# A change to a kernel

A Trainium2 kernel in raw Bass. Each change is traced through the code before it is run; then its result is given, and at the end why.

## The inputs

From the reference program:

~~~python
D_MODEL = 1024
BATCH = 1
SEQ = 512
DEPTH = 1
HEAD_DIM = 64
NSA_HEADS = 8
NSA_KV_GROUPS = 2
NSA_HPG = NSA_HEADS // NSA_KV_GROUPS
CMP_BLOCK = 32
CMP_STRIDE = 16
CMP_HIDDEN = 256
SEL_BLOCK = 64
SEL_TOPK = 16
NSA_WINDOW = 512
Q_BLOCK = 128
FORCE_SCORE = 1e6
DIL_GROUPS = ((128, 1), (512, 4), (2048, 16))
DIL_HPG = 4
DIL_HEADS = DIL_HPG * len(DIL_GROUPS)
DIL_BLOCK = 128
D_FF = -(-8 * D_MODEL // (3 * 256)) * 256
NSA_Q = NSA_HEADS * HEAD_DIM
NSA_KV = 3 * 2 * NSA_KV_GROUPS * HEAD_DIM
NSA_GATE = NSA_HEADS * 3
DIL_QKV = 3 * DIL_HEADS * HEAD_DIM
MERGE_GATE = 2 * D_MODEL
IN_SPLITS = tuple(int(c) for c in np.cumsum([NSA_Q, NSA_KV, NSA_GATE, DIL_QKV]))
D_IN = NSA_Q + NSA_KV + NSA_GATE + DIL_QKV + MERGE_GATE
NSA_OUT = NSA_HEADS * HEAD_DIM
DIL_OUT = DIL_HPG * HEAD_DIM
N_ALIBI = NSA_HEADS + DIL_HEADS
EPS = 1e-6
NEG_INF = -1e30
TINY = 1e-30
kernel_name = "hybrid_nsa_dilated_alibi_trunk"
_drawn_inputs = setup_inputs
def setup_inputs(seed: int = 0) -> dict:
    key = jax.random.key(seed)
    ks = jax.random.split(key, 16)
    def nrm(k, shape, fan):
        return jax.random.normal(k, shape, jnp.float32) * (fan ** -0.5)
    def gain(k, shape):
        return 1.0 + 0.01 * jax.random.normal(k, shape, jnp.float32)
    return {
        "x": jax.random.normal(ks[0], (BATCH, SEQ, D_MODEL), jnp.float32),
        "norm_mix": gain(ks[1], (DEPTH, D_MODEL)),
        "w_in": nrm(ks[2], (DEPTH, D_MODEL, D_IN), D_MODEL),
        "pe_k": 0.1 * jax.random.normal(ks[3], (DEPTH, CMP_BLOCK, HEAD_DIM), jnp.float32),
        "pe_v": 0.1 * jax.random.normal(ks[4], (DEPTH, CMP_BLOCK, HEAD_DIM), jnp.float32),
        "w_ck1": nrm(ks[5], (DEPTH, CMP_BLOCK * HEAD_DIM, CMP_HIDDEN), CMP_BLOCK * HEAD_DIM),
        "w_ck2": nrm(ks[6], (DEPTH, CMP_HIDDEN, HEAD_DIM), CMP_HIDDEN),
        "w_cv1": nrm(ks[7], (DEPTH, CMP_BLOCK * HEAD_DIM, CMP_HIDDEN), CMP_BLOCK * HEAD_DIM),
        "w_cv2": nrm(ks[8], (DEPTH, CMP_HIDDEN, HEAD_DIM), CMP_HIDDEN),
        "w_up_nsa": nrm(ks[9], (DEPTH, NSA_OUT, D_MODEL), NSA_OUT),
        "w_up_dil": nrm(ks[10], (DEPTH, DIL_OUT, D_MODEL), DIL_OUT),
        "w_out": nrm(ks[11], (DEPTH, D_MODEL, D_MODEL), D_MODEL),
        "norm_ffn": gain(ks[12], (DEPTH, D_MODEL)),
        "w_ffn_in": nrm(ks[13], (DEPTH, D_MODEL, 2 * D_FF), D_MODEL),
        "w_ffn_out": nrm(ks[14], (DEPTH, D_FF, D_MODEL), D_FF),
        "norm_final": gain(ks[15], (D_MODEL,)),
    }
def setup_inputs(seed=0):
    import zlib
    import numpy as np
    out = dict(_drawn_inputs(seed))
    spreads = {}
    factors = {'norm_mix': 8.0, 'pe_k': 8.0, 'pe_v': 10.514, 'norm_ffn': 33.077, 'norm_final': 32.717}
    for name, (base, spread) in spreads.items():
        noise = np.random.default_rng([zlib.crc32(name.encode()), seed]).standard_normal(out[name].shape)
        drawn = base * np.exp(spread * noise) if base else spread * noise
        out[name] = __import__('jax').numpy.asarray(drawn.astype(out[name].dtype))
    for name, factor in factors.items():
        out[name] = (out[name] * factor).astype(out[name].dtype)
    return out
~~~

## The kernel

This version passes the check below. Parts that the changes do not touch are left out, as marked.

~~~python
from contextlib import ExitStack
import concourse.bass as bass
from concourse import mybir
F32 = mybir.dt.float32
F32R = mybir.dt.float32r
I32 = mybir.dt.int32
ALU = mybir.AluOpType
ACT = mybir.ActivationFunctionType
AX = mybir.AxisListType
P = 128
D = 1024
S = 512
KC = D // P
TT = S // P
HD = 64
NH = 8
# ... lines 17 to 26 left out
QSCALE = HD ** -0.5
SLOPE = [2.0 ** (-8.0 * k / 20) for k in range(1, 21)]
SLOPE_DIL = [SLOPE[0:4], SLOPE[4:8], SLOPE[16:20]]
SLOPE_NSA = SLOPE[8:16]
# ... lines 31 to 33 left out
U_CMP, U_QB, U_KB, U_VB, U_QA, U_KA, U_VA, U_GM, U_UP, U_WO, U_IN, U_OUT = 0, 1, 4, 7, 10, 12, 13, 14, 22, 26, 30, 52
# ... lines 35 to 39 left out
Q_OFF = [0, 128, 384, 768]
# ... lines 41 to 52 left out
def schedule():
# ... lines 54 to 91 left out
    for n in range(2 * NH):
# ... lines 93 to 97 left out
        if n % 2 == 0 and n < 2 * NH - 2:
# ... lines 99 to 134 left out
def trunk(nc, x, norm_mix, w_in, pe_k, pe_v, w_ck1, w_ck2, w_cv1, w_cv2, w_up_nsa, w_up_dil,
          w_out, norm_ffn, w_ffn_in, w_ffn_out, norm_final, out, scratch):
    with ExitStack() as ctx:
        def sem(name):
            return ctx.enter_context(nc.semaphore(name))
        def at(name, shape, offset, dt=F32):
            return nc.alloc_sbuf_tensor_at(name, [P, *shape], dt, offset=offset)
        A = BASE
        E = A + 32768
# ... lines 144 to 147 left out
        G = Dd + 36864
        H = G + 4 * 4400
# ... lines 150 to 167 left out
        nbias = at("nsa_bias", [2, S], H + 14464)
# ... lines 169 to 173 left out
        sp = [at("probs0", [1280], E), at("probs1", [1280], E + 8192)]
        cbias = at("cmp_bias", [TT, NH, CMP], H + 4096)
# ... lines 176 to 178 left out
        dist = at("dist", [S], G + 512, I32)
        cmask = at("cmask", [S], G + 2560)
# ... lines 181 to 195 left out
        gate = at("gate", [TT, NH * 3], G + 15552)
        st = at("st", [4, 8], G + 15936)
        ust = at("ust", [2, 4, TT], G + 16064)
# ... lines 199 to 205 left out
        rrow = at("rrow", [S], H + 12288)
        rdiag = at("r_diag", [TT, P], H + 8192)
        ones = at("ones", [P], G + 17024)
        rhalf = at("rhalf", [2, TT], H + 14368)
        ctmp = at("cmp_tmp", [2, S], Fo)
        ya = at("ya", [4, S], H)
        yb = at("yb", [2, S], H + 8192)
        sc = at("cmp_p", [TT, NH, CMP], H)
        th = at("tanh_h", [4 * 2 * CMP], H + 4096)
        mhi, mlo = nhi, nlo
        x2 = at("x2", [TT, D], C)
        hhi, hlo = (at(f"h_{k}", [KC, S], Dd + o, F32R) for k, o in (("hi", 0), ("lo", 16384)))
        mt = at("merge_tmp", [2, 3, S], Fo - 2048)
        actt = at("act_t", [FT, S], A)
        ahi, alo = (at(f"a_{k}", [2, 2, S], A + 45056 + o, F32R) for k, o in (("hi", 0), ("lo", 8192)))
        tg = at("tanh_g", [2, S], A + 61440)
        tm = at("gate_mul", [2, S], A + 65536)
        gfin = at("gfin", [D], G + 512)
        sq = at("square", [D], H)
        gs = at("gate_scaled", [2, S], H + 4096)
        xg = at("xg", [TT, D], Dd)
        ps = [ctx.enter_context(nc.psum_tensor(f"bank{i}", [P, 512], F32)) for i in range(8)]
        x_in = [sem(f"x_in{i}") for i in range(TT)]
        rows_in, w2_in, gfin_in, x2_in = sem("rows_in"), sem("w2_in"), sem("gfin_in"), sem("x2_in")
        wck_in = [sem("wck_k_in"), sem("wck_v_in")]
        raw_full = [sem("raw_full0"), sem("raw_full1")]
        hi_done, lo_done, w_used = sem("hi_done"), sem("lo_done"), sem("w_used")
        pool_step, consts_ready = sem("pool_step"), sem("consts_ready")
        dve_step = sem("dve_step")
        rows_turned, cvec_ready = sem("rows_turned"), sem("cvec_ready")
        ss_ready, n_turned, n_hi, n_lo = (sem(k) for k in ("ss_ready", "n_turned", "n_hi", "n_lo"))
        first_raw, first_hi, first_lo = (sem(k) for k in ("first_raw", "first_hi", "first_lo"))
        r_ready, rdiag_ready, r_spread, rrow_ready, ones_ready = (
            sem(k) for k in ("r_ready", "rdiag_ready", "r_spread", "rrow_ready", "ones_ready"))
        cmp_tile_evac, rhalf_ready = sem("cmp_tile_evac"), sem("rhalf_ready")
        tile_ready, tile_evac_act, tile_evac_dve = (sem(k) for k in ("tile_ready", "tile_evac_act", "tile_evac_dve"))
        gm_tanh = sem("gm_tanh")
        cmp_tile_ready, blk_zeroed, blk_same, blk_cross, h_ready, h_tanh, hs_ready = (
            sem(k) for k in ("cmp_tile_ready", "blk_zeroed", "blk_same", "blk_cross", "h_ready",
                              "h_tanh", "hs_ready"))
        kv_ready, kv_evac = sem("kv_ready"), sem("kv_evac")
        v_rows_out = [sem("v_rows1_out"), sem("v_rows2_out")]
        v_rows_in = [sem("v_rows1_in"), sem("v_rows2_in")]
        ds_ready, ds_max, ds_exp, dstat_out, dstat_in, de_sub, de_exp, dw_ready, dw_out, dw_in = (
            sem(k) for k in ("ds_ready", "ds_max", "ds_exp", "dstat_out", "dstat_in", "de_sub", "de_exp",
                             "dw_ready", "dw_out", "dw_in"))
        dp_ready, dt_ready, dt_evac_act, dt_evac_dve, do_ready, do_evac = (
            sem(k) for k in ("dp_ready", "dt_ready", "dt_evac_act", "dt_evac_dve", "do_ready", "do_evac"))
# ... lines 254 to 259 stand in the diff
            sem(k) for k in ("s_ready", "s_max", "s_exp", "p_ready", "t_ready", "t_hi", "t_lo",
                             "o_ready", "y_half", "y_evac"))
        q_hi, q_lo, k_hi, k_lo, v_hi, v_lo = (sem(k) for k in ("q_hi", "q_lo", "k_hi", "k_lo", "v_hi", "v_lo"))
        y_hi, y_lo = sem("y_hi"), sem("y_lo")
        ab_ready, m_sum, m_hi, m_lo = (sem(k) for k in ("ab_ready", "m_sum", "m_hi", "m_lo"))
        wo_ready, x2_sum, x2_ss, h_turned, h_hi, h_lo = (
            sem(k) for k in ("wo_ready", "x2_sum", "x2_ss", "h_turned", "h_hi", "h_lo"))
        gu_ready, g_scaled, gu_tanh, gt_mul, gu_free = (
            sem(k) for k in ("gu_ready", "g_scaled", "gu_tanh", "gt_mul", "gu_free"))
        a_hi, a_lo, fo_ready, x3_sum, x3_ss, fin_ready, out_done = (
            sem(k) for k in ("a_hi", "a_lo", "fo_ready", "x3_sum", "x3_ss", "fin_ready", "out_done"))
        xg_ready, r3_ready, last_ready = (sem(k) for k in ("xg_ready", "r3_ready", "last_ready"))
        def slot_view(ring, u, k, n):
            return ring[u % 2][:, 0:k * n].rearrange("p (k n) -> p k n", k=k)
        def unit_used(u):
            if u == U_CMP:
                return cmp_tile_ready, 2
            if u < U_UP:
                return tile_ready, LAST_TILE[u] - 1
            if u < U_WO:
                return ab_ready, 2 * (u - U_UP) + 2
            if u < U_IN - 1:
                return w_used, u - U_WO + 1
            return wo_ready, 2 * TT
        def rows_of(g):
            return slice(HD * g, HD * g + HD)
        def v_columns(b, g):
            return va[:, :, 128 * b + HD * g:128 * b + HD * g + HD]
        v_rows = [nc.dram_tensor(f"v_rows{g}", (S, 256), F32, kind="Internal").ap() for g in (1, 2)]
        def blk_part(eng, a, g, s):
            rows = slice(HD * s, HD * s + HD)
            src = ctmp[HD * g:HD * g + HD, a, :].rearrange("p (s q c) -> p s q c", s=2, q=8)[:, s]
            code = cvec[rows, 16 + PP * a:32 + PP * a].rearrange("p (b q) -> p b q", q=8)
            for b in range(2):
                ins = eng.tensor_tensor(
                    blk[a][rows, 8 * b:8 * b + 8, g, 0:31], src[:, :, b:b + 31],
                    code[:, b, :].unsqueeze(2).to_broadcast([HD, 8, 31]), ALU.add)
            return ins
        block = ctx.enter_context(nc.Block())
        @block.sync
        def _(sp_):
            w_in_v = w_in[0].rearrange("(k p) n -> p k n", p=P)
            def load(u):
                if u >= 2:
                    sp_.wait_ge(lo_done, u - 1)
                full = raw_full[u % 2]
                if u < U_UP:
                    dst = slot_view(raw, u, KC, VA_N if u == U_VA else 256)
# ... lines 308 to 376 left out
            sp_.wait_ge(o_ready, 16)
# ... lines 378 to 404 left out
                    sp_.wait_ge(fin_ready, t + 1)
                else:
                    sp_.wait_ge(last_ready, 1)
                sp_.dma_start(out[0, P * t:P * t + P, :], xg[:, t, :]).then_inc(out_done, 16)
            sp_.wait_ge(out_done, 16 * TT)
        @block.gpsimd
        def _(pool):
            steps = [0]
            def link(ins):
                steps[0] += 1
                ins.then_inc(pool_step, 1)
                pool.wait_ge(pool_step, steps[0])
            link(pool.memset(ident[:], 0.0))
            pool.affine_select(out=ident[:], in_=ident[:], compare_op=ALU.not_equal, fill=1.0, base=0,
                               pattern=[[-1, P]], channel_multiplier=1).then_inc(consts_ready, 1)
            pool.iota(dist[:], [[-1, S]], base=384, channel_multiplier=1).then_inc(consts_ready, 1)
            link(pool.memset(cmask[:], 0.0))
            link(pool.affine_select(out=cmask[:], in_=cmask[:], compare_op=ALU.is_ge, fill=NEG, base=384,
                                    pattern=[[-1, S]], channel_multiplier=1))
            pool.affine_select(out=mask0[:], in_=cmask[:, 256:512], compare_op=ALU.is_ge, fill=NEG, base=0,
                               pattern=[[1, 256]], channel_multiplier=-1).then_inc(consts_ready, 1)
            pool.iota(distc[:], [[P, TT], [-16, CMP]], base=-31, channel_multiplier=1).then_inc(consts_ready, 1)
            link(pool.memset(maskc[:], 0.0))
            pool.affine_select(out=maskc[:], in_=maskc[:], compare_op=ALU.is_ge, fill=NEG, base=-31,
                               pattern=[[P, TT], [-16, CMP]], channel_multiplier=1).then_inc(consts_ready, 1)
            pool.memset(ones[:], 1.0).then_inc(ones_ready, 1)
            pool.wait_ge(n_turned, KC)
            pool.memset(blk[0][:], 0.0).then_inc(blk_zeroed, 1)
            pool.memset(blk[1][:], 0.0).then_inc(blk_zeroed, 1)
            pool.wait_ge(blk_zeroed, 2)
            for a in range(2):
                pool.wait_ge(cmp_tile_evac, a + 1)
                for g in range(2):
                    ins = blk_part(pool, a, g, g)
                ins.then_inc(blk_same, 1)
            def stack_vc(g):
                for r in range(4):
                    rows = slice(CMP * r, CMP * r + CMP)
                    ins = pool.tensor_copy(vcst[rows, r, HD:2 * HD], vc[rows, g, :])
                ins.then_inc(vc_hi, 1)
                pool.wait_ge(vc_hi, g + 1)
                for r in range(4):
                    rows = slice(CMP * r, CMP * r + CMP)
                    ins = pool.tensor_tensor(vcst[rows, r, 0:HD], vc[rows, g, :],
                                             vcst[rows, r, HD:2 * HD].bitcast(F32), ALU.subtract)
                ins.then_inc(vc_ready, 1)
            pool.wait_ge(cbias_ready, 1)
            pool.wait_ge(kv_evac, 2)
# ... lines 453 to 460 stand in the diff
                                   ALU.subtract).then_inc(m_lo, 1)
            pool.wait_ge(gfin_in, 16)
            pool.wait_ge(h_lo, 2 * TT)
            for t in range(3):
                pool.wait_ge(x3_sum, 2 * t + 2)
                pool.tensor_tensor(xg[:, t, :], x2[:, t, :], gfin[:], ALU.mult).then_inc(xg_ready, 1)
        @block.scalar
        def _(act):
            def split_hi(u):
                act.wait_ge(raw_full[u % 2], raw_count(u))
                if u >= 2:
                    act.wait_ge(*unit_used(u - 2))
                n = unit_parts(u)[1]
                act.copy(whi[u % 2][:, 0:n], raw[u % 2][:, 0:n]).then_inc(hi_done, 1)
            for row, src in ((0, norm_mix[0]), (8, norm_ffn[0])):
                act.dma_start(crows[row:row + 8, :], src.rearrange("(a b) -> a b", b=P)).then_inc(rows_in, 16)
            for row, src in ((16, pe_k), (32, pe_v)):
                act.dma_start(crows[row:row + PP, :],
                              src[0].rearrange("(a two) d -> a (two d)", two=2)).then_inc(rows_in, 16)
            act.wait_ge(first_raw, 16)
            act.copy(whi[0][:, 0:1024], raw[0][:, 0:1024]).then_inc(first_hi, 1)
            for t in range(TT):
                act.wait_ge(x_in[t], 16)
                if t >= 2:
                    act.wait_ge(ss_ready, t - 1)
                act.activation(xsq[:, t % 2, :], xs[:, t, :], ACT.Square,
                               accum_out=st[:, 0, t:t + 1]).then_inc(ss_ready, 1)
            act.wait_ge(cvec_ready, 1)
            def turned_hi(k):
                act.wait_ge(n_turned, k + 1)
                act.activation(nhi[:, k, :], ps[k % 4][:], ACT.Copy, scale=cvec[:, k:k + 1]).then_inc(n_hi, 1)
            for k in range(5):
                turned_hi(k)
            act.wait_ge(raw_full[0], 16)
            act.copy(whi[0][:, 1024:2048], raw[0][:, 1024:2048]).then_inc(hi_done, 1)
            for k in range(5, KC):
                turned_hi(k)
            def tile(n):
                u, a = TILES[n]
                if a == 0:
                    split_hi(u + 1)
                if u == U_CMP:
                    return
                b = ps[TILE_BANK[n]]
                if u >= U_GM:
                    act.wait_ge(tile_evac_dve, evac_count(n))
                    f = 2 * (u - U_GM) + a
                    act.activation(gm[:, f, :], gm[:, f, :], ACT.Tanh, scale=0.5).then_inc(gm_tanh, 1)
                elif by_act(n):
# ... lines 510 to 512 left out
                    if u == U_VA:
                        act.activation(gate[:, a, :], b[:, 256:VA_N], ACT.Tanh, scale=rhalf[:, 0, a:a + 1]).then_inc(gate_tanh, 1)
# ... lines 515 to 517 left out
                    act.activation(dst, b[:, 0:256], ACT.Copy, scale=st[:, 3, a:a + 1]).then_inc(tile_evac_act, 1)
            def cmp_hidden():
                act.wait_ge(h_ready, 1)
                act.activation(th[:], ps[2][:, 0:256], ACT.Tanh, scale=0.5).then_inc(h_tanh, 1)
            def exps(buf, cuts, bias, sums, done):
                for i, (a, b) in enumerate(cuts):
                    ins = act.activation(buf[:, a:b], buf[:, a:b], ACT.Exp, scale=-1.0, bias=bias[i], accum_out=sums[i])
                ins.then_inc(done, 1)
            def nsa_exps(n):
                act.wait_ge(s_max, n + 1)
                exps(sp[n % 2], [(Q_OFF[i], Q_OFF[i] + P * (i + 1)) for i in range(TT)],
                     [ust[:, n % 2, 0, i:i + 1] for i in range(TT)],
                     [ust[:, n % 2, 1, i:i + 1] for i in range(TT)], s_exp)
# ... lines 531 to 541 left out
            for job, n in SCHEDULE:
# ... lines 543 to 582 left out
                elif job == "split_v":
                    if n >= 2:
                        act.wait_ge(o_ready, 5 + n)
# ... lines 586 to 590 left out
                elif job == "turn":
                    if n:
                        act.wait_ge(o_ready, n)
# ... lines 594 to 602 left out
                elif job == "out" and n % 2:
                    act.wait_ge(o_ready, n + 1)
# ... lines 605 to 616 left out
            for t in range(TT):
                for half in range(2):
                    act.wait_ge(h_turned, 2 * t + half + 1)
                    for k in range(4 * half, 4 * half + 4):
                        ins = act.activation(hhi[:, k, P * t:P * t + P], ps[2 * t + half][:, P * (k % 4):P * (k % 4) + P],
                                             ACT.Copy, scale=cvec[:, 8 + k:9 + k])
# ... lines 623 to 633 left out
            def tanh_gate(i, s):
                act.wait_ge(g_scaled, i * 2 + (s + 1))
                act.wait_ge(gt_mul, i * 2 + (s + 1))
                act.activation(tg[:, s, :], gs[:, s, :], ACT.Tanh, scale=0.5).then_inc(gu_tanh, 1)
# ... lines 638 to 659 left out
            def final_scale(t):
                act.wait_ge(xg_ready, t + 1)
                act.wait_ge(r3_ready, t // 2 + 1)
                act.activation(xg[:, t, :], xg[:, t, :], ACT.Copy, scale=st[:, 3, t:t + 1]).then_inc(fin_ready, 1)
# ... lines 664 to 671 left out
        def _(dve):
            steps = [0]
            def link(ins):
                steps[0] += 1
                ins.then_inc(dve_step, 1)
                dve.wait_ge(dve_step, steps[0])
# ... lines 678 to 682 left out
            def rsqrt(ss, v, y, t1, done=None):
                link(dve.tensor_scalar(v, ss, 1.0 / D, EPS, ALU.mult, ALU.add))
                link(dve.tensor_scalar(t1.bitcast(I32), v.bitcast(I32), 1, None, ALU.logical_shift_right))
                link(dve.tensor_scalar(y.bitcast(I32), t1.bitcast(I32), -1.0, float(0x5F3759DF), ALU.mult, ALU.add))
                for step in range(3):
                    link(dve.tensor_tensor(t1, y, y, ALU.mult))
                    link(dve.scalar_tensor_tensor(out=t1, in0=t1, scalar=-0.5, in1=v, op0=ALU.mult, op1=ALU.mult))
                    last = dve.scalar_tensor_tensor(out=y, in0=t1, scalar=1.5, in1=y, op0=ALU.add, op1=ALU.mult)
# ... lines 691 to 693 left out
                    else:
                        link(last)
            def r_diagonal(norm):
                ins = dve.tensor_tensor(rdiag[:], ident[:].unsqueeze(1).to_broadcast([P, TT, P]),
                                        st[:, 3, 0:4].unsqueeze(2).to_broadcast([P, TT, P]), ALU.mult)
                ins.then_inc(rdiag_ready, 1)
            def spread_r(norm, bank):
                dve.wait_ge(r_spread, norm + 1)
                dve.tensor_copy(rrow[:], ps[bank][:]).then_inc(rrow_ready, 1)
                dve.wait_ge(rrow_ready, norm + 1)
            dve.wait_ge(rows_turned, 1)
            dve.tensor_copy(cvec[:], ps[4][:, 0:48]).then_inc(cvec_ready, 1)
            dve.wait_ge(cvec_ready, 1)
            dve.wait_ge(first_hi, 1)
            dve.tensor_tensor(wlo[0][:, 0:1024], raw[0][:, 0:1024], whi[0][:, 0:1024].bitcast(F32),
                              ALU.subtract).then_inc(first_lo, 1)
            for k in range(KC):
                dve.wait_ge(n_hi, k + 1)
                dve.scalar_tensor_tensor(out=nlo[:, k, :], in0=ps[k % 4][:], scalar=cvec[:, k:k + 1],
                                         in1=nhi[:, k, :].bitcast(F32), op0=ALU.mult, op1=ALU.subtract).then_inc(n_lo, 1)
                if k == 4:
                    dve.wait_ge(hi_done, 1)
                    dve.tensor_tensor(wlo[0][:, 1024:2048], raw[0][:, 1024:2048], whi[0][:, 1024:2048].bitcast(F32),
                                      ALU.subtract).then_inc(lo_done, 1)
            dve.wait_ge(ss_ready, TT)
            rsqrt(st[:, 0, 0:4], st[:, 0, 4:8], st[:, 3, 0:4], st[:, 3, 4:8], (r_ready, 1))
            dve.wait_ge(consts_ready, 1)
            r_diagonal(0)
            dve.tensor_scalar(rhalf[:, 0, :], st[:, 3, 0:4], 0.5, None, ALU.mult).then_inc(rhalf_ready, 1)
            def turned_lo(lo, hi, bank, gain, t, half, done):
                for k in range(4 * half, 4 * half + 4):
                    ins = dve.scalar_tensor_tensor(
                        out=lo[:, k, P * t:P * t + P], in0=bank[:, P * (k % 4):P * (k % 4) + P],
                        scalar=gain[:, k:k + 1], in1=hi[:, k, P * t:P * t + P].bitcast(F32),
                        op0=ALU.mult, op1=ALU.subtract)
                ins.then_inc(done, 1)
            def dil_bias():
                dve.wait_ge(consts_ready, 5)
                m2i = mask2[:].bitcast(I32)
                link(dve.tensor_scalar(m2i, dist[:, 384:512], 3, None, ALU.bitwise_and))
                link(dve.tensor_scalar(mask2[:], m2i, 0.0, NEG, ALU.is_gt, ALU.mult))
                link(dve.tensor_tensor(mask2[:], mask2[:], cmask[:, 384:512], ALU.add))
                for h in range(4):
                    for g, (a, b, mask) in enumerate(((0, 256, mask0[:]), (256, 384, cmask[:, 384:512]), (384, 512, mask2[:]))):
                        ins = dve.scalar_tensor_tensor(
                            out=dbias[:, h, a:b], in0=dist[:, 512 - (b - a):512],
                            scalar=-SLOPE_DIL[g][h] * min(DIL[g], 4), in1=mask, op0=ALU.mult, op1=ALU.add)
                link(ins)
            def cmp_bias():
                for h in range(NH):
# ... lines 744 to 752 stand in the diff
                    split_lo(u + 1)
                if u == U_CMP:
                    if a == 0:
                        spread_r(0, 0)
                    dve.wait_ge(cmp_tile_ready, a + 1)
                    dst = ctmp[:, a, :].rearrange("p (s q c) -> p c q s", s=2, q=8)
                    src, row = (v.rearrange("p (c q s) -> p c q s", q=8, s=2) for v in (ps[4 + a][:], rrow[:]))
                    dve.tensor_tensor(dst, src, row, ALU.mult).then_inc(cmp_tile_evac, 1)
                elif u == U_VA:
                    dve.wait_ge(gate_tanh, a + 1)
                    dve.tensor_scalar(gate[:, a, :], gate[:, a, :], 0.5, 0.5, ALU.mult, ALU.add).then_inc(gate_ready, 1)
                elif not by_act(n):
                    dve.wait_ge(tile_ready, n - 1)
                    src, row = ps[TILE_BANK[n]][:], rrow[:]
                    if u < U_VB:
                        g = (u - U_QB) % 3
                        dst = (qb if u < U_KB else kb)[:, 2 * g + a, :]
                        if g:
                            dst = dst.rearrange("p (r t) -> p r t", r=4)
                            src, row = (v.rearrange("p (t r) -> p r t", r=4) for v in (src, row))
                    elif u < U_KA:
                        dst = qa[:, 2 * (u - U_QA) + a, :]
                    elif u == U_KA:
                        if a == 0:
                            dve.wait_ge(v_rows_in[0], 16)
                        dst = ka[:, a, :]
                    else:
                        dst = gm[:, 2 * (u - U_GM) + a, :]
                    scale = QSCALE if u < U_KB or U_QA <= u < U_KA else 1.0
                    dve.scalar_tensor_tensor(out=dst, in0=src, scalar=scale, in1=row,
                                             op0=ALU.mult, op1=ALU.mult).then_inc(tile_evac_dve, 1)
                    if u == U_QB:
                        if a == 0:
                            dve.wait_ge(blk_zeroed, 2)
                            dve.wait_ge(cmp_tile_evac, 2)
                        for g in range(2):
                            ins = blk_part(dve, a, g, 1 - g)
                        ins.then_inc(blk_cross, 1)
            def cmp_hidden():
                dve.wait_ge(h_tanh, 1)
                dve.scalar_tensor_tensor(out=hs[:].rearrange("p a b -> p (a b)"), in0=th[:], scalar=1.0,
                                         in1=ps[2][:, 0:256], op0=ALU.add, op1=ALU.mult).then_inc(hs_ready, 1)
                dil_bias()
            def cmp_kv():
                link(dve.memset(kc[:], 0.0))
                dve.wait_ge(kv_ready, 1)
                for g in range(2):
                    rows, cols = slice(HD * g, HD * g + HD), slice(CMP * g, CMP * g + CMP)
                    ins = dve.tensor_scalar(kc[rows, cols], ps[3][rows, cols], 0.5, None, ALU.mult)
                ins.then_inc(kv_evac, 1)
# ... lines 803 to 810 stand in the diff
                h = 2 * (n // 6) + hh
                dve.wait_ge(ds_ready, n + 1)
                if n >= 6:
                    dve.wait_ge(dt_ready, 2 * (n - 6) + 2)
                for i in range(TT):
                    a, b = dil_cuts(g)[i]
                    bank, c = B_PLACE[i] if g == 0 else (0, P * i)
                    base = (0, 256, 384)[g]
                    end = base + (256 if g == 0 else P)
                    ins = dve.tensor_tensor_reduce(
                        dp[:, hh, a:b], ps[bank][:, c:c + b - a], dbias[:, h, end - (b - a):end], -1.0, -NEG,
                        ALU.add, ALU.min, dm[:, g, i, hh:hh + 1])
                ins.then_inc(ds_max, 1)
            def dil_merge(half):
                dve.wait_ge(ds_exp, 6 * half + 6)
                dve.wait_ge(dstat_in, 32 * half + 32)
                stat = [dm[:, 0, :, :], tok[:, :, 0, :], tok[:, :, 1, :]]
                link(dve.tensor_tensor(dmx[:, 0], stat[0][:, :, 0:2], stat[1][:, :, 0:2], ALU.min))
                link(dve.tensor_tensor(dmx[:, 1], stat[2][:, :, 0:2], dmx[:, 0], ALU.min))
                for g in range(NG):
                    ins = dve.tensor_tensor(de[:, g], dmx[:, 1], stat[g][:, :, 0:2], ALU.subtract)
                ins.then_inc(de_sub, 1)
                dve.wait_ge(de_exp, half + 1)
                for g in range(NG):
                    link(dve.tensor_tensor(dz[:, g], stat[g][:, :, 2:4], de[:, g], ALU.mult))
                link(dve.tensor_tensor(dmx[:, 0], dz[:, 0], dz[:, 1], ALU.add))
                link(dve.tensor_tensor(dmx[:, 1], dz[:, 2], dmx[:, 0], ALU.add))
                link(dve.reciprocal(dmx[:, 2], dmx[:, 1]))
                if half:
                    dve.wait_ge(dw_out, 32)
                for g in range(NG):
                    ins = dve.tensor_tensor(dw[:, g], de[:, g], dmx[:, 2], ALU.mult)
                ins.then_inc(dw_ready, 1)
                dil_scale(6 * half)
                dil_scale(6 * half + 1)
            def dil_scale(n):
                m = n % 6
                g, hh = m // 2, m % 2
                if m == 0:
                    dve.wait_ge(dw_ready, n // 6 + 1)
                if m == 2:
                    dve.wait_ge(dw_in, 32 * (n // 6) + 32)
                for i, (a, b) in enumerate(dil_cuts(g)):
                    w = dw[:, 0, i, hh:hh + 1] if g == 0 else dwl[:, g - 1, i, hh:hh + 1]
                    ins = dve.tensor_scalar(dp[:, hh, a:b], dp[:, hh, a:b], w, None, ALU.mult)
                ins.then_inc(dp_ready, 1)
            def dil_turn(n):
                if 1 <= n % 6 < 5:
# ... lines 859 to 864 left out
            def dil_out(n):
# ... lines 866 to 873 left out
                else:
                    dve.wait_ge(do_evac, n - 1)
                    yv = y.rearrange("p (t r) -> p r t", r=4)
                    dve.tensor_tensor(yv, o.rearrange("p (r t) -> p r t", r=4), yv, ALU.add).then_inc(do_evac, 1)
            def cmp_scores():
                dve.wait_ge(cs_ready, 1)
                dve.wait_ge(cbias_ready, 1)
                for i in range(TT):
                    dst, bias = (v[:, i].rearrange("p (g j) n -> p j g n", g=2) for v in (sc, cbias))
                    src = ps[i // 2][:, 256 * (i % 2):256 * (i % 2) + 256].rearrange("p (j g n) -> p j g n", j=4, g=2)
                    ins = dve.tensor_tensor(dst, src, bias, ALU.add)
                ins.then_inc(cs_added, 1)
                dve.wait_ge(cs_added, 1)
                s3 = sc[:].rearrange("p i h n -> p (i h) n")
                link(dve.tensor_reduce(cst[:, 0], s3, AX.X, ALU.max))
                link(dve.tensor_scalar(cst[:, 0], cst[:, 0], NEG / 10, None, ALU.max))
                dve.tensor_tensor(s3, s3, cst[:, 0].unsqueeze(2).to_broadcast([P, 32, CMP]),
                                  ALU.subtract).then_inc(cs_sub, 1)
            def cmp_scale():
                s3 = sc[:].rearrange("p i h n -> p (i h) n")
                dve.wait_ge(cs_exp, 1)
                link(dve.tensor_reduce(cst[:, 1], s3, AX.X, ALU.add))
                link(dve.tensor_scalar(cst[:, 1], cst[:, 1], TINY, None, ALU.max))
                link(dve.reciprocal(cst[:, 0], cst[:, 1]))
                dve.wait_ge(gate_ready, TT)
                c0 = cst[:, 0].rearrange("p (i h) -> p i h", i=TT)
                g0 = gate[:].rearrange("p i (h b) -> p i h b", b=3)
                link(dve.tensor_tensor(cst[:, 1].rearrange("p (i h) -> p i h", i=TT), c0, g0[:, :, :, 0], ALU.mult))
                dve.tensor_tensor(s3, s3, cst[:, 1].unsqueeze(2).to_broadcast([P, 32, CMP]),
                                  ALU.mult).then_inc(cp_ready, 1)
            def cmp_turn():
                for g in range(2):
                    dve.wait_ge(pc_hi_ready, g + 1)
                    dve.tensor_tensor(pclo[g][:], ps[g][:], pchi[g][:].bitcast(F32), ALU.subtract).then_inc(pc_lo_ready, 1)
            def split_q(h):
                rows, others = rows_of(h // 4), rows_of(1 - h // 4)
                dve.wait_ge(q_hi, h + 1)
                dve.tensor_tensor(qst[h % 2][others, :], qa[rows, h % 4, :], qst[h % 2][rows, :].bitcast(F32),
                                  ALU.subtract).then_inc(q_lo, 1)
            def split_k(m):
                rows = rows_of(m // 2)
                dve.wait_ge(k_hi, m + 1)
                for half in range(2):
                    ins = dve.tensor_tensor(kst[rows_of(half), m % 2, 1, :], ka[rows, m % 2, :],
                                            kst[rows, m % 2, 0, :].bitcast(F32), ALU.subtract)
                ins.then_inc(k_lo, 1)
            def split_v(m):
                v = vst[m % 2]
                dve.wait_ge(v_hi, m + 1)
                dve.tensor_tensor(v[:, :, 0:HD], v_columns(m % 2, m // 2), v[:, :, HD:2 * HD].bitcast(F32),
                                  ALU.subtract).then_inc(v_lo, 1)
            def scores(n):
                dve.wait_ge(s_ready, n + 1)
                if n == 0:
# ... lines 928 to 933 stand in the diff
                    ins = dve.tensor_tensor_reduce(
# ... lines 935 to 949 stand in the diff
                    dve.tensor_tensor(ptlo[:, a:b], ps[3 + k][:, 0:b - a], pthi[:, a:b].bitcast(F32),
                                      ALU.subtract).then_inc(t_lo, 1)
            def head_out(h):
                dve.wait_ge(y_half, h + 1)
                dve.tensor_tensor(ya[rows_of(h // 4), h % 4, :], ps[6][0:HD, :], ytmp[0:HD, :], ALU.add).then_inc(y_evac, 1)
            def y_split_lo(part):
                for k in ((0, 1), (2,))[part]:
                    a, b, src = ((4, 6, yb[:]), (0, 3, ya[:, 0:3, :]), (3, 4, ya[:, 3:4, :]))[k]
                    dve.wait_ge(y_hi, k + 1)
                    dve.tensor_tensor(ylo[:, a:b, :], src, yhi[:, a:b, :].bitcast(F32), ALU.subtract).then_inc(y_lo, 1)
            for job, n in SCHEDULE:
                if job == "tile":
                    tile(n)
                elif job == "cmp_hidden":
                    cmp_hidden()
                elif job == "cmp_kv":
                    cmp_kv()
                elif job == "dil_scores":
                    dil_scores(n)
                elif job == "dil_merge":
                    dil_merge(n)
                elif job == "dil_turn":
                    dil_turn(n)
                elif job == "dil_out":
                    dil_out(n)
                elif job == "cmp_scale":
                    cmp_scale()
                elif job == "cmp_turn":
                    cmp_turn()
                elif job == "cmp_scores":
                    cmp_scores()
# ... lines 981 to 999 stand in the diff
                    split_k(n)
                elif job == "split_v":
                    split_v(n)
            for f in range(KC):
                if f % 2 == 0:
                    split_lo(U_UP + f // 2 + 1)
                dve.wait_ge(ab_ready, f + 1)
                if f == 0:
                    dve.wait_ge(gm_tanh, 2 * KC)
                if f >= 2:
                    dve.wait_ge(m_hi, f - 1)
                    dve.wait_ge(m_lo, f - 1)
                for k in range(2):
                    ins = dve.scalar_tensor_tensor(out=mt[:, f % 2, k, :], in0=gm[:, 8 * k + f, :], scalar=1.0,
                                                   in1=ps[2 * (f % 2) + k][:], op0=ALU.add, op1=ALU.mult)
                link(ins)
                dve.tensor_tensor(mt[:, f % 2, 2, :], mt[:, f % 2, 0, :], mt[:, f % 2, 1, :], ALU.add).then_inc(m_sum, 1)
            for u in range(U_WO + 1, U_IN + 1):
                split_lo(u)
            dve.sem_inc(gt_mul, 2)
            dve.sem_inc(gu_free, 2)
            dve.sem_inc(gu_tanh, 2)
            dve.wait_ge(x2_in, 16 * TT)
            def residual(t, factor, ready, done):
                for half in range(2):
                    dve.wait_ge(ready, 2 * t + half + 1)
                    q = x2[:, t, 512 * half:512 * half + 512]
                    dve.scalar_tensor_tensor(out=q, in0=ps[2 * t + half][:], scalar=factor, in1=q,
                                             op0=ALU.mult, op1=ALU.add).then_inc(done, 1)
            def h_low(t):
                for half in range(2):
                    dve.wait_ge(h_hi, 2 * t + half + 1)
                    turned_lo(hlo, hhi, ps[2 * t + half], cvec[:, 8:16], t, half, h_lo)
            for t in range(TT):
                residual(t, 0.5, wo_ready, x2_sum)
                if t:
                    h_low(t - 1)
            h_low(TT - 1)
            dve.wait_ge(x2_ss, TT)
            rsqrt(st[:, 1, 0:4], st[:, 1, 4:8], st[:, 3, 0:4], st[:, 3, 4:8], (r_ready, 2))
            r_diagonal(1)
            link(dve.tensor_scalar(rhalf[:, 1, :], st[:, 3, 0:4], 0.5, None, ALU.mult))
            def ffn_in_lo(i, s):
                o = 1 - s
                dve.wait_ge(hi_done, i * 2 + (U_IN + 2 + s))
                dve.tensor_tensor(wlo[o][:, 0:2048], raw[o][:, 0:2048], whi[o][:, 0:2048].bitcast(F32),
                                  ALU.subtract).then_inc(lo_done, 1)
            def ffn_in_act(i, s):
                dve.wait_ge(gu_ready, i * 2 + (s + 2))
                dve.wait_ge(gu_tanh, i * 2 + (s + 1))
                dve.tensor_tensor(gs[:, s, :], ps[2 * s][:], rrow[:], ALU.mult).then_inc(g_scaled, 1)
                dve.wait_ge(gu_tanh, i * 2 + (s + 3))
                dve.wait_ge(gu_free, i * 2 + (s + 1))
                dve.scalar_tensor_tensor(out=tm[:, s, :], in0=tg[:, s, :], scalar=1.0, in1=gs[:, s, :],
                                         op0=ALU.add, op1=ALU.mult).then_inc(gt_mul, 1)
                dve.wait_ge(gt_mul, i * 2 + (s + 3))
                dve.tensor_tensor(actt[:, i * 2 + s, :], ps[2 * s + 1][:], tm[:, s, :],
                                  ALU.mult).then_inc(gu_free, 1)
# ... lines 1058 to 1085 left out
            for pair in range(2):
                for t in (2 * pair, 2 * pair + 1):
                    residual(t, rhalf[:, 1, t:t + 1], fo_ready, x3_sum)
                if pair:
                    dve.wait_ge(x3_sum, 2 * TT)
                    link(dve.tensor_tensor(xg[:, t, :], x2[:, t, :], gfin[:], ALU.mult))
# ... lines 1092 to 1095 left out
            dve.tensor_scalar(xg[:, 3, :], xg[:, 3, :], st[:, 3, 3:4], None, ALU.mult).then_inc(last_ready, 1)
        @block.tensor
        def _(pe):
# ... lines 1099 to 1246 left out
            def scores(n):
# ... lines 1248 to 1250 left out
                else:
                    pe.wait_ge(s_max, n)
# ... lines 1253 to 1261 left out
            def turn(n):
                pe.wait_ge(p_ready, n + 1)
# ... lines 1264 to 1267 left out
                for js in ((0,), (1, 3), (2,)):
                    for j in js:
                        bank, c = K_PLACE[j]
                        for i in range(j, TT):
                            a = Q_OFF[i] + P * j
                            ins = pe.transpose(ps[bank][:, c + P * (i - j):c + P * (i - j) + P],
                                               sp[n % 2][:, a:a + P], ident[:])
                    ins.then_inc(t_ready, 1)
            def out_(n):
# ... lines 1277 to 1279 left out
                if b == 0:
# ... lines 1281 to 1284 left out
                    pe.wait_ge(vc_ready, g + 1)
# ... lines 1286 to 1293 left out
                ins.then_inc(o_ready, 1)
# ... lines 1295 to 1444 left out
~~~

## The check

Each version is built for the chip and then run in the instruction-level simulator with its race detector on. The run must end, and the outputs must be finite and agree with the reference within bounds. A version can fail by a data race, a semaphore race, a deadlock, NaN or inf, wrong values, a read of memory that it has not written, or a refusal by the build. The simulator fills memory that was never written with NaN and refuses most reads of bytes that still belong to an earlier tile. The race detector takes semaphore waits and drains, with what follows from them, as order. Queue order serves between TensorE's matmuls and transposes, except in the row-tile case below; on another engine it does not order a compute instruction's write after an earlier compute instruction's read, whatever the distance. It also counts as data races, when nothing orders them, two engines on one PSUM bank and 32-partition quadrant, reads included; two matmuls from different row tiles of one tiling mode into one bank and quadrant; and two Pool instructions in which different Q7 cores both read or both write the same 16 partitions, the cores being counted from each operand's start partition. A wait on an engine's compute instruction covers its earlier compute instructions. Most reads of SBUF or PSUM bytes last written under another tensor's name are refused, padding included.

## Change 1, to the kernel above

~~~diff
--- before.py
+++ after.py
@@ -254,6 +254,7 @@
         cs_ready, cs_added, cs_sub, cs_exp, cp_ready, ct_ready, pc_hi_ready, pc_lo_ready = (
             sem(k) for k in ("cs_ready", "cs_added", "cs_sub", "cs_exp", "cp_ready", "ct_ready",
                              "pc_hi_ready", "pc_lo_ready"))
+        pw_ready, nbias_part, nbias_ready = (sem(k) for k in ("pw_ready", "nbias_part", "nbias_ready"))
         cbias_ready, vc_zeroed, vc_hi, vc_ready = (sem(k) for k in ("cbias_ready", "vc_zeroed", "vc_hi", "vc_ready"))
         gate_tanh, gate_ready = sem("gate_tanh"), sem("gate_ready")
         s_ready, s_max, s_exp, p_ready, t_ready, t_hi, t_lo, o_ready, y_half, y_evac = (
@@ -453,8 +454,30 @@
             pool.memset(vcst[:].bitcast(F32), 0.0).then_inc(vc_zeroed, 1)
             pool.wait_ge(vc_zeroed, 1)
             stack_vc(0)
-            pool.wait_ge(o_ready, 7)
-            stack_vc(1)
+            pool.wait_ge(vc_ready, 1)
+            def nsa_bias(h):
+                if h >= 2:
+                    pool.wait_ge(s_max, 2 * h - 2)
+                pool.tensor_scalar(nbias[:, h % 2, :], dist[:], -SLOPE_NSA[h], 1.0, ALU.mult, ALU.mult).then_inc(nbias_part, 1)
+                pool.wait_ge(nbias_part, h + 1)
+                pool.tensor_tensor(nbias[:, h % 2, :], nbias[:, h % 2, :], cmask[:], ALU.add).then_inc(nbias_ready, 1)
+            def scale(n):
+                pool.wait_ge(pw_ready, n + 1)
+                for i in range(TT):
+                    q = sp[n % 2][:, Q_OFF[i]:Q_OFF[i] + P * (i + 1)]
+                    ins = pool.tensor_scalar(q, q, ust[:, n % 2, 3, i:i + 1], 1.0, ALU.mult, ALU.mult)
+                ins.then_inc(p_ready, 1)
+            nsa_bias(0)
+            nsa_bias(1)
+            for n in range(2 * NH):
+                scale(n)
+                if n == 8:
+                    pool.wait_ge(p_ready, n + 1)
+                    pool.wait_ge(o_ready, 7)
+                    stack_vc(1)
+                    pool.wait_ge(vc_ready, 2)
+                if n % 2 and n < 2 * NH - 4:
+                    nsa_bias(n // 2 + 2)
             for f in range(KC):
                 pool.wait_ge(m_hi, f + 1)
                 pool.tensor_tensor(mlo[:, f, :], mt[:, f % 2, 2, :], mhi[:, f, :].bitcast(F32),
@@ -744,9 +767,6 @@
                     ins = dve.scalar_tensor_tensor(out=cbias[:, :, h, :], in0=distc[:], scalar=-SLOPE_NSA[h],
                                                    in1=maskc[:], op0=ALU.mult, op1=ALU.add)
                 ins.then_inc(cbias_ready, 1)
-            def nsa_bias(h):
-                link(dve.scalar_tensor_tensor(out=nbias[:, h % 2, :], in0=dist[:], scalar=-SLOPE_NSA[h],
-                                              in1=cmask[:], op0=ALU.mult, op1=ALU.add))
             def tile(n):
                 u, a = TILES[n]
                 if a == 0:
@@ -803,8 +823,6 @@
                 dve.wait_ge(kv_ready, 2)
                 dve.tensor_scalar(vc[:], ps[2][:, 128:256].rearrange("p (g d) -> p g d", g=2), 0.5, None, ALU.mult).then_inc(kv_evac, 1)
                 cmp_bias()
-                nsa_bias(0)
-                nsa_bias(1)
             def dil_scores(n):
                 m = n % 6
                 g, hh = m // 2, m % 2
@@ -928,6 +946,8 @@
                     dve.wait_ge(dt_ready, 24)
                 if n >= 2:
                     dve.wait_ge(t_ready, 3 * (n - 1))
+                if n % 2 == 0:
+                    dve.wait_ge(nbias_ready, n // 2 + 1)
                 for i in range(TT):
                     bank, c = S_PLACE[i]
                     w = P * (i + 1)
@@ -935,15 +955,14 @@
                         sp[n % 2][:, Q_OFF[i]:Q_OFF[i] + w], ps[bank][:, c:c + w], nbias[:, n // 2 % 2, 384 - P * i:512],
                         -1.0, -NEG, ALU.add, ALU.min, ust[:, n % 2, 0, i:i + 1])
                 ins.then_inc(s_max, 1)
-            def scale(n):
+            def pass_weights(n):
                 h, b = n // 2, n % 2
                 dve.wait_ge(s_exp, n + 1)
+                if n >= 2:
+                    dve.wait_ge(p_ready, n - 1)
                 link(dve.reciprocal(ust[:, n % 2, 2, :], ust[:, n % 2, 1, :]))
-                link(dve.tensor_tensor(ust[:, n % 2, 3, :], ust[:, n % 2, 2, :], gate[:, :, 3 * h + 1 + b], ALU.mult))
-                for i in range(TT):
-                    q = sp[n % 2][:, Q_OFF[i]:Q_OFF[i] + P * (i + 1)]
-                    ins = dve.tensor_scalar(q, q, ust[:, n % 2, 3, i:i + 1], None, ALU.mult)
-                ins.then_inc(p_ready, 1)
+                dve.tensor_tensor(ust[:, n % 2, 3, :], ust[:, n % 2, 2, :], gate[:, :, 3 * h + 1 + b],
+                                  ALU.mult).then_inc(pw_ready, 1)
             def turn(n):
                 for k, (a, b) in enumerate(T_CUTS):
                     dve.wait_ge(t_hi, 3 * n + k + 1)
@@ -981,19 +1000,17 @@
                 elif job == "scores":
                     scores(n)
                     if n == 0:
-                        scale(0)
+                        pass_weights(0)
                 elif job == "turn":
                     turn(n)
                     if n < 15:
-                        scale(n + 1)
+                        pass_weights(n + 1)
                     else:
                         y_split_lo(0)
                 elif job == "out" and n % 2:
                     head_out(n // 2)
                     if n == 15:
                         y_split_lo(1)
-                    elif n < 12:
-                        nsa_bias(n // 2 + 2)
                 elif job == "split_q":
                     split_q(n)
                 elif job == "split_k":
~~~

### Trace

1. The diff, hunk by hunk.
- Hunk 1: adds semaphores `pw_ready`, `nbias_part`, `nbias_ready`.
- Hunk 2: Pool gains `nsa_bias` (writes `nbias`, reads `dist`, `cmask`) and `scale` (in place on `sp[n % 2]`, pointer scalar `ust[:, n % 2, 3, i]`, increments `p_ready`). `stack_vc(1)` moves behind `scale(8)`.
- Hunks 3 and 4: remove the DVE `nsa_bias` and its calls in `cmp_kv`.
- Hunk 5: DVE `scores(n)` waits `nbias_ready >= n // 2 + 1` for even n.
- Hunk 6: DVE `scale` becomes `pass_weights`, which writes `ust[:, n % 2, 2:4]` and increments `pw_ready`.
- Hunk 7: renames the calls and drops the DVE `nsa_bias(n // 2 + 2)` after `head_out`.

2. Operand legality. `nbias`, `dist`, `cmask`, `sp` and `ust` are all SBUF tensors on 128 partitions from partition 0. The Trainium skill, "GPSIMD Engine Reference", states that GpSimd has no PSUM port; none of these operands needs one. Whether the builder accepts an I32 input (`dist`) with an F32 output, or a pointer scalar, on a Pool `tensor_scalar`, the Trainium skill does not say. This stays as residual risk.

3. Inputs of Pool `nsa_bias(0)`. `dist` comes from a Pool `iota` and `cmask` from a linked Pool `affine_select`. `link` waits on `pool_step`, and a wait on an engine's compute instruction covers its earlier compute instructions, so the `iota` is covered too. DVE only reads these two in the printed lines.

4. Does the first `nbias` write land on live bytes? `nbias` spans H+14464 to H+18560. `rrow` is H+12288 to H+14336 and `rhalf` is H+14368 to H+14400, both below it. Before `nsa_bias(0)` Pool has passed `pool.wait_ge(cbias_ready, 1)`. That count comes from the last instruction of `cmp_bias()`, directly after which the old DVE `nsa_bias(0)` stood. Pool therefore inherits everything DVE had waited on at that point, plus completion of all earlier DVE work. The allocations in lines 144 to 195 are partly left out, so other tenants of these bytes cannot be listed.

5. `nbias` slot reuse. `scores(n)` reads slot `n // 2 % 2`.
- The calls are h = 0 and 1 before the loop. Then odd n below 12 (1, 3, ..., 11) gives h = 2, 3, ..., 7. That is eight biases in order, so `nbias_part` and `nbias_ready` both reach h + 1 after bias h.
- h = 2 overwrites slot 0, last read by `scores(0)` and `scores(1)`. It waits `s_max >= 2`, which `scores(1)` raises. h = 5 (slot 1, readers n = 6, 7) waits for 8. h = 7 (slot 1, readers n = 10, 11) waits for 12. Each value equals the last reader plus one.
- The write and the in-place add are separated by `pool.wait_ge(nbias_part, h + 1)`.
- Readers: n = 0 waits 1, n = 4 waits 3 (h = 2), n = 14 waits 8 (h = 7). Odd n follows on the same queue behind the wait of n − 1, for the same h.
- Pool's own earlier add on the slot (bias h − 2) precedes the `nbias_part` wait of bias h − 1, which covers it.

6. Bias values. The old form was `dist * -slope + cmask`. The new form is `dist * -slope * 1.0`, then `+ cmask`. The arithmetic is the same in fp32.

7. `scale(n)` against ACT and DVE. Pool waits `pw_ready >= n + 1`. That increment sits on the DVE multiply that writes `ust[:, n % 2, 3, :]`, issued after `dve.wait_ge(s_exp, n + 1)`. The exps into `sp[n % 2]` and the scalar are both complete. The four slices are 0:128, 128:384, 384:768 and 768:1280, which are disjoint. `p_ready` rides on the last, and PE keeps `pe.wait_ge(p_ready, n + 1)`.

8. Does `pass_weights(n)` overwrite a scalar that Pool still reads? Row 3 of slot `n % 2` was read by `scale(n − 2)`, which brings `p_ready` to n − 1. `dve.wait_ge(p_ready, n - 1)` matches this: n = 2 waits 1, n = 15 waits 14. Row 2 was read by the DVE multiply of n − 2, which `scale(n − 2)` waited on through `pw_ready`, so the same wait closes that too.

9. What went with the removed `link` calls? The old `link` on the multiply also ordered DVE's reads of `gate` and `ust` row 2. The ACT `accum_out` into row 1 for n + 2 waits `s_max >= n + 3`, a later DVE instruction, so the reciprocal's read is covered. `scores(n + 2)` rewrites `sp[n % 2]` after `t_ready >= 3 * (n + 1)`, the transposes of `turn(n)`, which follow `p_ready >= n + 1`. The chain now passes through Pool and still holds.

10. `stack_vc(1)` neighbours. It waits `p_ready >= 9` before, `o_ready >= 7` for the readers of `vcst`, and `vc_ready >= 2` after. `stack_vc(0)` is followed by `vc_ready >= 1`. The row slices `CMP * r` are fenced from the full-width Pool ops on both sides. The unfenced Pool neighbours `scale(1)` then `nsa_bias(2)` both start at partition 0, so each core keeps its own 16 partitions, and the tensors differ.

11. Can the waits form a cycle? The order of `SCHEDULE` (lines 54 to 134) is left out.
- `stack_vc(1)` needs `scale(8)`, which needs `pass_weights(8)` after DVE `turn(7)` and `scores(8)`. PE waits `vc_ready >= 2` inside `out_` with b == 0 and g = 1, taken here as n = 8, since heads 4 to 7 use `h // 4 = 1`. `out_(8)` consumes the product of `turn(8)`, which already needs `p_ready >= 9`. Nothing before `scale(8)` depends on it.
- `o_ready >= 7` comes from `out_(6)`, which needs only `scale(6)` and earlier. `scale(9)` is held behind this, and `out_(6)` would have to be queued behind PE `turn(9)` to block.
- `nbias_ready >= 3` for `scores(4)` needs `scale(1)`, hence `pass_weights(1)` after DVE `turn(0)`. `scores(4)` itself already waits `t_ready >= 9`, the third turn, so `turn(0)` stands earlier on DVE in any order consistent with reuse of banks 3 + k. Its `s_max >= 2` is met earlier. For `scores(14)`, bias 7 follows `scale(11)` with the same margin.
- `pass_weights(n)` waits on `scale(n − 2)`, which needs earlier DVE work and, from `scale(9)` on, also `o_ready >= 7`.

12. Semaphore producers. `p_ready` and `nbias_ready` are now raised by Pool only, `pw_ready` by DVE only, each in order. There are 16 `pass_weights` calls (n = 0, then 1 to 15) against 16 `scale` calls. The `mlo` loop follows behind `m_hi` waits and still runs after the last `scale`.

13. Weighing. No fault follows from the printed lines. The riskiest new access is Pool's overwrite of an `nbias` slot that DVE `scores` read, closed by `pool.wait_ge(s_max, 2 * h - 2)`. Next is DVE's rewrite of `ust` row 3, closed by `dve.wait_ge(p_ready, n - 1)`. The remaining uncertainty is the builder's handling of the Pool `tensor_scalar` forms and the unprinted schedule. The version is expected to pass.

Verdict before the run: it passes the check (chance of passing: 80 in 100).

### Result

The version passed the check. It also gave the right result on a Trainium2 chip.

## Why change 1 passed

A near version failed with a data race:

~~~text
RaceCondition: Serialization hazard (Pool instruction with Q7 core 0 reading SBUF partitions 32-47 then Pool instruction with Q7 core 2 reading SBUF partitions 32-47): the earlier instruction is Pool instruction #32 and engine Pool is only synchronized with Pool instructions through #30 when the current instruction issues; two Q7 cores both reading, or both writing, the same 16 SBUF partitions at the same time can corrupt data and hang the Pool engine (seen on trn2 hardware). Make the Pool engine wait for the earlier instruction's completion before it issues the current one.
Earlier instruction:
[cut]
~~~

From that version to this one:

~~~diff
--- before.py
+++ after.py
@@ -455,4 +455,5 @@
             pool.wait_ge(vc_zeroed, 1)
             stack_vc(0)
+            pool.wait_ge(vc_ready, 1)
             def nsa_bias(h):
                 if h >= 2:
@@ -472,6 +473,8 @@
                 scale(n)
                 if n == 8:
+                    pool.wait_ge(p_ready, n + 1)
                     pool.wait_ge(o_ready, 7)
                     stack_vc(1)
+                    pool.wait_ge(vc_ready, 2)
                 if n % 2 and n < 2 * NH - 4:
                     nsa_bias(n // 2 + 2)
~~~

The fragile place is the Pool queue, where `stack_vc` now neighbours full-width work. Its `rows = slice(CMP * r, CMP * r + CMP)` start at 0, 32, 64 and 96 (CMP is 32, since 256 = 4·2·n in `cmp_scores`).

The rule comes from the message and the check: cores count from each operand's start partition, and two cores must not both read the same 16 partitions unordered. For r = 1, core 0 reads 32-47; in a full-width instruction core 2 does.

The near pair is likely the r = 1 subtract of `stack_vc(0)` and the `tensor_scalar` on `dist` in `nsa_bias(0)`. `pool.wait_ge(vc_hi, g + 1)` covers the last copy, and that subtract comes two instructions later, as #32 follows #30. `pool.wait_ge(vc_ready, 1)` closes it. The waits on `p_ready` and `vc_ready` fence `stack_vc(1)` likewise; removing them alone was not run.

Before the change, `pool.wait_ge(o_ready, 7)` followed `stack_vc(0)`, likely ordered behind PE's `vc_ready` wait.

On trn2 this has been seen to corrupt data and hang the engine, as the message says; the near version was not run on a chip.

The trace in hindsight. Step 10 decided it: it named all three fences around `stack_vc`, though without the partition numbers or the two-core rule, and step 13 left them out of its ranking, putting `nbias` and `ust` reuse first. Step 4 rested on left-out allocations. Step 11 rested on the left-out `SCHEDULE` and on a guess that PE's wait with g = 1 sits at n = 8. The result settles step 2's doubt: the build accepted the I32 input and the pointer scalar on Pool, and the chip result was right. It also shows no wait cycle.

To carry over. When work moves onto the Pool queue, compare the start partition of each new instruction's operands with those of its neighbours. Where they differ over shared partitions, look for a completion wait between them, even if the tensors differ and both only read.
